# A change to a kernel

A Trainium2 kernel in raw Bass. Each change is traced through the code before it is run; then its result is given, and at the end why.

## The inputs

From the reference program:

~~~python
D_MODEL = 1024
BATCH = 1
SEQ = 1024
DEPTH = 2
DEC_BATCH = 8
DEC_SEQ = 8
PAST_LEN = 256
PAGE_SIZE = 128
N_A = DEPTH // 2
N_B = DEPTH - N_A
CONV_WIDTH = 3
WINDOWS = (128, 512, 2048)
DILATIONS = (1, 4, 16)
N_ATTN_GROUPS = 3
HEADS_PER_GROUP = 8
HEAD_DIM = D_MODEL // HEADS_PER_GROUP
N_KV_HEADS = HEADS_PER_GROUP
KV_WIDTH = N_KV_HEADS * HEAD_DIM
Q_WIDTH = N_ATTN_GROUPS * HEADS_PER_GROUP * HEAD_DIM
WINDOW_MAX = max(WINDOWS)
ROPE_THETA = 10000.0
MOE_GROUPS = 4
EXPERTS_PER_GROUP = 4
N_EXPERTS = MOE_GROUPS * EXPERTS_PER_GROUP
EXPERT_TOP_K = 2
D_EXPERT = D_MODEL // 2
EXPERT_BLOCK = 128
RMS_EPS = 1e-6
NEG_BIG = -1e30
kernel_name = 'yoco_shortconv_dilated_swa_hmoe_step'
_drawn_inputs = setup_inputs
def setup_inputs(seed: int = 0) -> dict:
    key = jax.random.key(seed)
    ks = jax.random.split(key, 24)
    def nrm(k, shape, scale):
        return jax.random.normal(k, shape, jnp.float32) * scale
    w_buf = min(WINDOW_MAX, PAST_LEN)
    return {
        'x_prompt': nrm(ks[0], (BATCH, SEQ, D_MODEL), 1.0),
        'x_sample': nrm(ks[1], (DEC_BATCH, DEC_SEQ, D_MODEL), 1.0),
        'cache_k': nrm(ks[2], (DEC_BATCH, w_buf, N_KV_HEADS, HEAD_DIM), 1.0),
        'cache_v': nrm(ks[3], (DEC_BATCH, w_buf, N_KV_HEADS, HEAD_DIM), 1.0),
        'state_conv': nrm(ks[4], (N_A, DEC_BATCH, CONV_WIDTH - 1, D_MODEL), 1.0),
        'norm_mix': 1.0 + nrm(ks[5], (DEPTH, D_MODEL), 0.02),
        'norm_ffn': 1.0 + nrm(ks[6], (DEPTH, D_MODEL), 0.02),
        'norm_kv': 1.0 + nrm(ks[7], (D_MODEL,), 0.02),
        'norm_final': 1.0 + nrm(ks[8], (D_MODEL,), 0.02),
        'conv_w_in': nrm(ks[9], (N_A, D_MODEL, 3 * D_MODEL), D_MODEL ** -0.5),
        'conv_kernel': nrm(ks[10], (N_A, CONV_WIDTH, D_MODEL), CONV_WIDTH ** -0.5),
        'conv_w_out': nrm(ks[11], (N_A, D_MODEL, D_MODEL), D_MODEL ** -0.5),
        'attn_w_q': nrm(ks[12], (N_B, D_MODEL, Q_WIDTH), D_MODEL ** -0.5),
        'attn_w_kv': nrm(ks[13], (D_MODEL, 2 * KV_WIDTH), D_MODEL ** -0.5),
        'attn_w_o': nrm(ks[14], (N_B, KV_WIDTH, D_MODEL), KV_WIDTH ** -0.5),
        'router_group_w': nrm(ks[15], (DEPTH, D_MODEL, MOE_GROUPS), D_MODEL ** -0.5),
        'router_group_b': nrm(ks[16], (DEPTH, MOE_GROUPS), 0.01),
        'router_expert_w': nrm(ks[17], (DEPTH, D_MODEL, N_EXPERTS), D_MODEL ** -0.5),
        'router_expert_b': nrm(ks[18], (DEPTH, N_EXPERTS), 0.01),
        'expert_w1': nrm(ks[19], (DEPTH, N_EXPERTS, D_MODEL, D_EXPERT), D_MODEL ** -0.5),
        'expert_w3': nrm(ks[20], (DEPTH, N_EXPERTS, D_MODEL, D_EXPERT), D_MODEL ** -0.5),
        'expert_w2': nrm(ks[21], (DEPTH, N_EXPERTS, D_EXPERT, D_MODEL), D_EXPERT ** -0.5),
    }
def setup_inputs(seed=0):
    import zlib
    import numpy as np
    out = dict(_drawn_inputs(seed))
    spreads = {}
    factors = {'norm_kv': 2.85, 'norm_final': 2.98, 'router_group_b': 3.779, 'router_expert_b': 3.31}
    for name, (base, spread) in spreads.items():
        noise = np.random.default_rng([zlib.crc32(name.encode()), seed]).standard_normal(out[name].shape)
        drawn = base * np.exp(spread * noise) if base else spread * noise
        out[name] = jnp.asarray(drawn.astype(out[name].dtype))
    for name, factor in factors.items():
        out[name] = (out[name] * factor).astype(out[name].dtype)
    return out
~~~

## The kernel

This version passes the check below. Parts that the changes do not touch are left out, as marked.

~~~python
import math
from contextlib import ExitStack
import numpy as np
import concourse.bass as bass
from concourse import mybir
F32 = mybir.dt.float32
F32R = mybir.dt.float32r
I32 = mybir.dt.int32
ALU = mybir.AluOpType
ACT = mybir.ActivationFunctionType
AX = mybir.AxisListType
D = 1024
SEQ = 1024
DEC_B, DEC_S = 8, 8
NSMP = DEC_B * DEC_S
NTOK = SEQ + NSMP
P = 128
TILES = (NTOK + P - 1) // P
NPAD = TILES * P
DK = D // P
PAST = 256
WINDOW_KEYS = 128
GROUPS = 3
HEADS = 8
HD = 128
NE = 16
# ... lines 27 to 32 left out
MBLK = (2 * NTOK + NE * (P - 1)) // P
# ... lines 34 to 37 left out
ROUTE = EG + NE
ONE = 1
def begin(eng, *sems):
    for s in sems:
        for one in s if isinstance(s, list) else [s]:
            eng.sem_inc(one, ONE)
# ... lines 44 to 53 left out
    def sb(self, name, shape, dt=F32):
        return self.stack.enter_context(self.nc.sbuf_tensor(self.tag + name, shape, dt))
# ... lines 56 to 59 left out
def stage_load(nc, G, A, W):
    S = G.sem
    W.x_ready = [S(f"ld_x{u}") for u in range(TILES // 3)]
    W.w_ready, c_ready, zeroed = S("ld_w"), S("ld_const"), S("ld_zeroed")
# ... lines 64 to 84 left out
def stage_norm(nc, G, tag, xh, xl, keep=None, W=None, early=None):
    S = G.sem
    squares, var_ok, root_ok, rstd_ok, rows_ok, tr_ok, high_ok, low_ok, kept, w_scaled, w_high = (
# ... lines 88 to 91 left out
    rows = c.sb("rows", [P, 3, D])
    SETS = TILES // 3
    junk = c.ps("junk", [P, 2, 512])
    tp = [c.ps(f"tp{u}", [P, DK, P]) for u in range(3)]
    parts = [slice(i * 3, i * 3 + 3) for i in range(SETS)] if W is not None else [slice(0, TILES)]
    with nc.Block() as block:
        if keep is not None:
            @block.sync
            def _(sp):
                to, source, sem = early
# ... lines 102 to 116 left out
        def _(act):
# ... lines 118 to 128 left out
            else:
                for i in range(SETS):
                    act.wait_ge(W.x_ready[i], (16 if i < SETS - 1 else 32) + ONE)
                    for t in range(i * 3, i * 3 + 3):
                        if t >= 1:
                            act.wait_ge(squares, t + ONE)
                        act.activation(junk[:, :, :].rearrange("p a n -> p (a n)"), G.h[:, t, :], ACT.Square,
                                       accum_out=G.ssq[:, t:t + 1]).then_inc(squares, 1)
# ... lines 137 to 145 left out
        def _(dve):
# ... lines 147 to 154 left out
            def low_part(t):
                dve.wait_ge(high_ok, t + 1 + ONE)
                dve.tensor_tensor(xl[:, :, t * P:(t + 1) * P], tp[t % 3][:, :, :], xh[:, :, t * P:(t + 1) * P].bitcast(F32),
                                  ALU.subtract).then_inc(low_ok, 1)
# ... lines 159 to 171 left out
        def _(pe):
            begin(pe, tr_ok)
            def transposes(t, u):
                pe.wait_ge(rows_ok, t + 1 + ONE)
                for k in range(DK):
                    mm = pe.transpose(tp[u][:, k, :], rows[:, u, k * P:(k + 1) * P], G.ident[:, :])
                mm.then_inc(tr_ok, 1)
# ... lines 179 to 185 left out
def stage_conv(nc, G, A, xh, xl, W, zT, w_out):
    S = G.sem
    w_ready = [S(f"cv_w_ready{u}") for u in range(2)]
    cb_ok, u_ok = ([S(f"cv_{n}{v}") for v in range(2)] for n in ("copied", "gated"))
    small_ready, scaled, high_ok, low_ok, prod_ok, chain, last_ok, stored, zero_ok, z_ok = (S("cv_" + n) for n in (
# ... lines 191 to 198 left out
    wh, wl = W.wh, W.wl
# ... lines 200 to 208 left out
    with nc.Block() as block:
# ... lines 210 to 236 left out
        def _(pool):
# ... lines 238 to 240 left out
            pool.memset(zT[:, :, NTOK:], 0.0).then_inc(zero_ok, 1)
            g = G.gcol[:, GAIN_MIX0, :].unsqueeze(2).to_broadcast([P, DK, 3 * P])
            def prepare(f, u, turn):
# ... lines 244 to 248 left out
                pool.tensor_tensor(wl[:, u], raw[u], wh[:, u].bitcast(F32), ALU.subtract).then_inc(low_ok, 1)
# ... lines 250 to 255 left out
        def _(pe):
            begin(pe, prod_ok)
            with pe.Fori(0, DK // 2) as i:
                for u in range(2):
                    pe.wait_ge(low_ok, i * 2 + u + ONE)
                    for n, (c0, cn) in enumerate(CHUNKS):
# ... lines 262 to 264 left out
                        for part in range(3):
                            for k in range(DK):
                                for q, (w, x) in enumerate(((wh, xh), (wh, xl), (wl, xh))):
                                    mm = pe.matmul(pp[part][m % 2][:, 0:cn], w[:, u, k, part, :], x[:, k, c0:c0 + cn],
                                                   start=(k == 0 and q == 0), stop=(k == DK - 1 and q == 2))
                        mm.then_inc(prod_ok, 1)
        @block.scalar
        def _(act):
            begin(act, cb_ok, high_ok)
            def high_part(f, u):
                act.wait_ge(scaled, f + ONE)
                act.activation(wh[:, u], raw[u], ACT.Copy).then_inc(high_ok, 1)
            def copies(i, u, n, c0, cn):
# ... lines 278 to 282 left out
                act.activation(csb[:, m % 2, 0:cn], pp[0][m % 2][:, 0:cn], ACT.Copy).then_inc(cb_ok[m % 2], 1)
# ... lines 284 to 295 left out
        def _(dve):
# ... lines 297 to 300 left out
            with dve.Fori(0, DK // 2) as i:
                for u in range(2):
# ... lines 303 to 306 left out
                    for n, (c0, cn) in enumerate(CHUNKS):
# ... lines 308 to 312 left out
                        if n == NC - 1:
                            up = dve.tensor_tensor(hist_view(u)[:, :, CONV - 1:],
                                                   q[:, w:cn].rearrange("p (b s) -> p b s", s=DEC_S),
                                                   cs[:, w:cn].rearrange("p (b s) -> p b s", s=DEC_S), ALU.mult)
                        up.then_inc(u_ok[m % 2], 1)
                    dve.wait_ge(u_ok[m % 2], i * NC + m // 2 + 1 + ONE)
                    dve.tensor_copy(last[:, bass.ds(f, 1), 0:CONV - 1], ub[:, u, SEQ:UW])
                    dve.tensor_copy(last[:, bass.ds(f, 1), CONV - 1:].rearrange("p a (b s) -> p (a b) s", s=CONV - 1),
                                    hist_view(u)[:, :, DEC_S:]).then_inc(last_ok, 1)
                    for j in range(CONV):
                        k = kc[:, bass.ds(f, 1), j]
                        for src, dst in (
                            (ub[:, u, j:j + SEQ], acc[:, 0:SEQ]),
                            (hist_view(u)[:, :, j:j + DEC_S], acc[:, SEQ:].rearrange("p (b s) -> p b s", s=DEC_S)),
                        ):
                            if j == 0:
                                op = dve.tensor_scalar(dst, src, k, None, ALU.mult)
                            else:
                                op = dve.scalar_tensor_tensor(out=dst, in0=src, scalar=k, in1=dst,
                                                              op0=ALU.mult, op1=ALU.add)
                            link(op)
                    assert link.n == LINKS
                    z = zT[:, bass.ds(f, 1), 0:NTOK].rearrange("p a n -> p (a n)")
                    dve.tensor_tensor(z, acc[:, :], z, ALU.mult).then_inc(z_ok, 1)
    c.close()
# ... lines 338 to 345 stand in the diff
    wl = c.sb("wl", [P, DK, D], F32R)
# ... lines 347 to 352 stand in the diff
        def _(sp):
            begin(sp, rest, x_ready)
            sp.dma_start(w.raw[:, w.early:, :], w.dram[:, w.early:, :]).then_inc(rest, 16)
            for who in range(2):
                sp.wait_ge(wl_ok[who], DK // 2 + ONE)
            sp.dma_start(G.h[:, 0:QT, :], A["x_prompt"].rearrange("b (t p) d -> p (b t) d", p=P)).then_inc(x_ready, 16)
            sp.dma_start(G.h[0:NSMP, QT, :], A["x_sample"].rearrange("b s d -> (b s) d")).then_inc(x_ready, 16)
        @block.gpsimd
        def _(pool):
            begin(pool, wl_ok[1], zeroed)
            for k in range(1, DK, 2):
                pool.wait_ge(wh_ok, k + 1 + ONE)
                pool.tensor_tensor(wl[:, k, :], w.raw[:, k, :], wh[:, k, :].bitcast(F32), ALU.subtract).then_inc(wl_ok[1], 1)
                pool.wait_ge(wl_ok[1], k // 2 + 1 + ONE)
            pool.memset(G.h[NSMP:P, QT, :], 0.0).then_inc(zeroed, 1)
# ... lines 368 to 439 stand in the diff
def halves(m, half):
    n = (DK, DK, DE // P)[m] // 2
    return slice(half * n, (half + 1) * n)
def stage_route(nc, G, A, tag, layer, R):
    S = G.sem
    scaled, gain_ready = S(f"{tag}_scaled"), S(f"{tag}_gain_ready")
    (var_ok, root_ok, rstd_ok, rows_ok, tr_ok, xt_ok, small_ready, logit_ok, bias_ok, chain, exp_in, exp_ok, both_ok,
     count_ok, hot_ok, tok_ok) = (S(f"{tag}_{n}") for n in (
         "var", "root", "rstd", "rows", "transposed", "xt", "small_ready", "logits", "biased", "chain", "exp_in",
         "exp", "both", "counted", "one_hot", "slot_tok"))
    stored = [S(f"{tag}_stored{u}") for u in range(3)]
    piece = S(f"{tag}_w_low_half")
    c = Ctx(nc, tag + "_")
    st = c.sb("stats", [P, 3, TILES])
    rows = c.sb("rows", [P, 3, D])
    xt = c.sb("xt", [P, 3, DK, P])
    wr = c.sb("wr", [P, DK, ROUTE])
    bias = c.sb("bias", [P, ROUTE])
    gain = c.sb("gain", [P, D])
    lg = c.sb("logits", [P, TILES, ROUTE])
    tp = [c.ps(f"tp{u}", [P, DK, P]) for u in range(3)]
    pl = [c.ps(f"pl{u}", [P, 512]) for u in range(2)]
    T = TILES
    e4 = c.sb("e4", [P, 6, T, EG])
# ... lines 464 to 471 left out
    ex = c.sb("ex", [P, 4, NE])
# ... lines 473 to 489 left out
    with nc.Block() as block:
        @block.sync
        def _(sp):
# ... lines 493 to 499 left out
            with sp.Fori(0, T // 3) as i:
                for u in range(3):
                    sp.wait_ge(rows_ok, i * 3 + u + 1 + ONE)
                    sp.dma_start(A["s_rows"][bass.ds((i * 3 + u) * P, P), :], rows[:, u, :]).then_inc(stored[u], 16)
# ... lines 504 to 511 left out
        def _(act):
# ... lines 513 to 515 left out
            def copy_out(t, u):
                act.wait_ge(tr_ok, t + 1 + ONE)
                act.activation(xt[:, u], tp[u][:, :, :], ACT.Copy).then_inc(xt_ok, 1)
# ... lines 519 to 524 left out
            def high(m):
                act.wait_ge(R.raw_ready[m], 16 + ONE)
                for half in range(2):
                    k = halves(m, half)
                    act.activation(R.wh[m][:, k, :], R.raw[m][:, k, :], ACT.Copy).then_inc(R.hi_ok[m], 1)
            high(0)
            act.wait_ge(exp_in, 1 + ONE)
            act.activation(exp_t[:, 1], exp_t[:, 0], ACT.Exp).then_inc(exp_ok, 1)
            act.wait_ge(exp_in, 2 + ONE)
            act.activation(e2, ge, ACT.Exp).then_inc(exp_ok, 1)
            high(1)
        @block.gpsimd
        def _(pool):
            begin(pool, R.lo_ok, piece)
            for m in range(2):
                for half in range(2):
                    k = halves(m, half)
                    pool.wait_ge(R.hi_ok[m], half + 1 + ONE)
# ... lines 543 to 551 left out
        def _(pe):
            begin(pe, tr_ok, logit_ok, count_ok, tok_ok)
            pe.wait_ge(small_ready, 16 * 5 + ONE)
            def transposes(t, u):
                pe.wait_ge(rows_ok, t + 1 + ONE)
                for k in range(DK):
                    mm = pe.transpose(tp[u][:, k, :], rows[:, u, k * P:(k + 1) * P], G.ident[:, :])
                mm.then_inc(tr_ok, 1)
            def logits(t, u):
                pe.wait_ge(xt_ok, t + 1 + ONE)
                pe.wait_ge(bias_ok, t + ONE)
                for k in range(DK):
                    mm = pe.matmul(pl[0][:, 0:ROUTE], xt[:, u, k, :], wr[:, k, :], start=(k == 0), stop=(k == DK - 1))
                mm.then_inc(logit_ok, 1)
# ... lines 566 to 579 left out
            for t in range(T):
                rows_in = P if t < T - 1 else NTOK - P * (T - 1)
                for k in range(2):
                    pe.wait_ge(hot_ok, n + 1 + ONE)
                    mm = pe.matmul(pl[1][:, 256:256 + MBLK], hr[0:rows_in, n % 2, :], hb[0:rows_in, n % 2, :],
                                   start=(n == 0), stop=(n == 2 * T - 1))
                    mm.then_inc(tok_ok, 1)
                    n += 1
        @block.vector
        def _(dve):
            dve.memset(ones[:, :], 1.0)
            begin(dve, var_ok, rstd_ok, rows_ok, scaled, bias_ok, exp_in, both_ok, hot_ok, chain)
            dve.tensor_scalar(st[:, 0, :], G.ssq[:, :], 1.0 / D, EPS, ALU.mult, ALU.add).then_inc(var_ok, 1)
# ... lines 593 to 595 left out
            def scale_rows(t, u):
                dve.tensor_scalar(rows[:, u, :], G.h[:, bass.ds(t, 1), :].rearrange("p a d -> p (a d)"),
                                  st[:, 2, bass.ds(t, 1)], None, ALU.mult).then_inc(scaled, 1)
                dve.wait_ge(scaled, t + 1 + ONE)
                dve.tensor_tensor(rows[:, u, :], rows[:, u, :], gain[:, :], ALU.mult).then_inc(rows_ok, 1)
            def add_bias(t):
                dve.wait_ge(logit_ok, t + 1 + ONE)
                dve.tensor_tensor(lg[:, bass.ds(t, 1), :].rearrange("p a n -> p (a n)"), pl[0][:, 0:ROUTE],
                                  bias[:, :], ALU.add).then_inc(bias_ok, 1)
# ... lines 605 to 689 left out
def stage_experts(nc, G, A, tag, layer, R):
    S = G.sem
# ... lines 692 to 700 left out
    HK = DE // P
    raw, raw_ready = R.raw, R.raw_ready
    wh = R.wh + [c.sb("wh_w2", [P, HK, D], F32R)]
    wl = R.wl + [c.sb("wl_w2", [P, HK, D], F32R)]
# ... lines 705 to 714 left out
    tp = c.ps("tp", [P, DK, P])
# ... lines 716 to 718 left out
    py = c.ps("py", [P, 2, 512])
# ... lines 720 to 915 left out
def stage_combine_out(nc, G, A, tag, R):
    S = G.sem
    got = [S(f"{tag}_gathered{u}") for u in range(3)]
    stored = [S(f"{tag}_stored{u}") for u in range(3)]
    first, done, sq, var_ok, root_ok, rstd_ok, out_ok, g_ready = (S(f"{tag}_{n}") for n in (
        "first", "added", "squares", "var", "root", "rstd", "out", "gain"))
    c = Ctx(nc, tag + "_")
    y = [[c.sb(f"y{u}{k}", [P, D]) for k in range(2)] for u in range(3)]
    junk = c.sb("junk", [P, 2, D])
    st = c.sb("stats", [P, 3, TILES])
    g = c.sb("gain", [P, D])
    rows = c.sb("rows", [P, 3, D])
    SETS = TILES // 3
    def rows_of(t):
        return P if t < TILES - 1 else NTOK - P * (TILES - 1)
# ... lines 931 to 993 left out
def layer_moe(nc, G, A, layer):
    R = Ctx(nc, f"moe{layer}_")
# ... lines 996 to 1002 left out
    R.wh, R.wl = ([X.sb(f"{part}_{m}", [P, DK, DE], F32R) for m in ("w1", "w3")] for part in ("high", "low"))
# ... lines 1004 to 1009 left out
def after(eng, sem, n):
    if n > 0:
        eng.wait_ge(sem, n)
# ... lines 1013 to 1015 left out
SMP_KEYS = PAST + NEWK
SLOTS = 1 + GROUPS
K_SLOT, Q_SLOT = 0, 1
QT = SEQ // P
PAIRS = 4
NSLOT = HEADS * SLOTS
class WeightRing:
    def __init__(self, G, c):
        S = G.sem
# ... lines 1025 to 1027 left out
        self.wh = c.sb("wh", [P, 2, DK, P], F32R)
        self.wl = c.sb("wl", [P, 2, DK, P], F32R)
# ... lines 1030 to 1041 left out
    def low(self, pool, q, to=None, high=None):
        pool.wait_ge(self.high_ok, q + 1)
        to = self.wl[:, q % 2] if to is None else to
        high = self.wh[:, q % 2] if high is None else high
        pool.tensor_tensor(to, self.raw[:, q % 2], high.bitcast(F32), ALU.subtract).then_inc(self.low_ok, 1)
def stage_values(nc, G, A, R, xh, xl, ring):
    S = G.sem
# ... lines 1049 to 1062 left out
    tp = [c.ps(f"tp{u}", [P, DK, P]) for u in range(2)]
    pv = [c.ps(f"pv{u}", [P, VH]) for u in range(4)]
    def rows_of(t):
        return P if t < TILES - 1 else NTOK - P * (TILES - 1)
    with nc.Block() as block:
# ... lines 1068 to 1114 left out
            def square(t):
                act.wait_ge(done, t + 1)
                act.activation(y[:, t % 2, 1, :], G.h[:, t, :], ACT.Square, accum_out=G.ssq[:, t:t + 1]).then_inc(sq, 1)
# ... lines 1118 to 1191 left out
        def _(pe):
            def transposes(t):
                pe.wait_ge(rows_ok, t + 1)
                after(pe, low_ok, t - 1)
                for k in range(DK):
                    mm = pe.transpose(tp[t % 2][:, k, :], y[:, t % 2, 0, k * P:(k + 1) * P], G.ident[:, :])
                mm.then_inc(tr_ok, 1)
            def values(i):
# ... lines 1200 to 1203 left out
                for k in range(DK):
# ... lines 1205 to 1208 left out
                    mm = pe.matmul(pv[i % 4][:, :], xh[:, k, rows], wvl[:, k, :], start=False, stop=(k == DK - 1))
# ... lines 1210 to 1237 left out
def stage_heads(nc, G, A, xh, xl, H, ring):
    S = G.sem
    c = H.c
    NC = len(CHUNKS)
    TL = group_tiles()
    NT = len(TL)
# ... lines 1244 to 1258 left out
    half = c.sb("half", [P, 384])
# ... lines 1260 to 1279 left out
    with nc.Block() as block:
        @block.sync
        def _(sp):
# ... lines 1283 to 1303 left out
            def rows_out(e, g):
# ... lines 1305 to 1310 left out
                og = A["s_og"][g, :, e, :]
# ... lines 1312 to 1326 left out
            for h in range(HEADS + 1):
# ... lines 1328 to 1344 left out
                if h == HEADS - 1:
                    sp.wait_ge(k_stored, 16 * (HEADS - 1))
                    sp.wait_ge(pv_ok, NSTEP * (HEADS - 1))
                    src = A["s_h"].rearrange("(t p) d -> p t d", p=P)
# ... lines 1349 to 1366 left out
        def _(pe):
            def project(x, part):
                q, n = divmod(x, NC)
                c0, cn = CHUNKS[n]
                if part == 0:
                    pe.wait_ge(ring.low_ok, q + 1)
                    after(pe, part_ok, x - 1)
                for k in PARTS[part]:
                    for m, (w, v) in enumerate(((ring.wh, xh), (ring.wh, xl), (ring.wl, xh))):
                        mm = pe.matmul(pj[x % 2][:, 0:cn], w[:, q % 2, k, :], v[:, k, c0:c0 + cn],
                                       start=(k == 0 and m == 0), stop=(k == DK - 1 and m == 2))
                if part == len(PARTS) - 1:
                    mm.then_inc(proj_ok, 1)
            def scores(e, a):
# ... lines 1381 to 1386 left out
                if a < NT:
                    g, t, rows, keys, _ = TL[a]
                    mm = pe.matmul(out[:, 0:width(a)], rows(hT[:, e % 2, Q_SLOT + g, :]), keys(kT), start=True, stop=True)
                else:
                    if a == NT:
                        pe.wait_ge(q_ok, (e + 1) * GROUPS)
# ... lines 1393 to 1397 left out
                    mm = pe.matmul(out[:, PAST:SMP_KEYS], qs[:, e % 2, b0:b0 + 4, :].rearrange("p b q -> p (b q)"), kT[:, SEQ:],
                                   start=True, stop=True)
                mm.then_inc(sc_ok, 1)
            def p_transposes(e, a):
                m = e * NSTEP + a
                pe.wait_ge(exp_ok, m + 1)
                after(pe, pt_ok, m - 1)
                for b in range(-(-width(a) // P)):
                    w = min(P, width(a) - b * P)
                    mm = pe.transpose(ppt[m % 2][0:w, b, :], pr[:, m % 3, b * P:b * P + w], G.ident[:, :])
                mm.then_inc(pt_ps, 1)
            def weighted(e, a):
# ... lines 1410 to 1415 left out
                if a < NT:
# ... lines 1417 to 1419 left out
                    for b, key in enumerate(keys):
                        mm = pe.matmul(out, pt[:, m % 3, b, :], vb[:, g, key, :], start=(b == 0), stop=(b == len(keys) - 1))
                else:
# ... lines 1423 to 1425 left out
                    for j in range(4):
                        for k in range(PAST // P):
                            mm = pe.matmul(out[32 * j:32 * j + 32, :], pt[:, m % 3, k, 32 * j:32 * j + 32],
                                           vc[:, (a - NT) * 4 + j, k, :], start=False, stop=(k == PAST // P - 1),
                                           skip_group_check=True)
                mm.then_inc(pv_ok, 1)
# ... lines 1432 to 1441 left out
        def _(act):
            def high_part(q):
                if q < NSLOT:
                    act.wait_ge(ring.scaled, q + 1)
                    act.wait_ge(proj_ok, (q - 1) * NC)
                    act.activation(ring.wh[:, q % 2], ring.raw[:, q % 2], ACT.Copy).then_inc(ring.high_ok, 1)
                else:
                    act.wait_ge(ring.ready[q % 2], 16 * (q // 2 + 1))
                    act.wait_ge(proj_ok, NSLOT * NC)
                    act.activation(H.wh[:, q - NSLOT, :], ring.raw[:, q % 2].rearrange("p k n -> p (k n)"), ACT.Copy)\
                        .then_inc(ring.high_ok, 1)
            def exp(e, a):
                m = e * NSTEP + a
                act.wait_ge(masked, m + 1)
                after(act, pt_ps, m - 2)
                act.activation(pr[:, m % 3, 0:width(a)], sc[:, m % 2, 0:width(a)], ACT.Exp, bias=stat(a, 0), scale=-1.0,
                               accum_out=stat(a, 1)).then_inc(exp_ok, 1)
# ... lines 1459 to 1467 left out
            def evict(e, b):
                act.wait_ge(pv_ok, e * NSTEP + min((b + 1) * PAIRS, NSTEP))
                bank = po[(e * NBATCH + b) % 2]
                if b < NBATCH - 1:
                    g, t = TL[b * PAIRS][:2]
                    act.activation(ob[:, g, t:t + PAIRS, 0:HD], bank[:, :].rearrange("p (t c) -> p t c", c=HD),
                                   ACT.Copy).then_inc(ev_ok, 1)
# ... lines 1475 to 1493 left out
        def _(dve):
            dve.wait_ge(table_ready, 16 * 5)
            HALF = HD // 2
            def rope(x):
# ... lines 1498 to 1506 left out
                dve.tensor_tensor(half[0:HALF, 0:cn], bank[HALF:, 0:cn], sin[HALF:, c0:c0 + cn], ALU.mult)
                dve.tensor_tensor(half[HALF:, 0:cn], bank[0:HALF, 0:cn], sin[0:HALF, c0:c0 + cn], ALU.mult).then_inc(part_ok, 1)
                dve.wait_ge(part_ok, x + 1)
                dve.tensor_tensor(dst, dst, half[:, 0:cn], ALU.add).then_inc(rope_ok, 1)
                if s != K_SLOT and n == NC - 1:
                    dve.wait_ge(rope_ok, x + 1)
                    dve.tensor_copy(qs[:, h % 2, :, (s - Q_SLOT) * DEC_S:(s - Q_SLOT + 1) * DEC_S],
                                    hT[:, h % 2, s, SEQ:].rearrange("p (b n) -> p b n", n=DEC_S)).then_inc(q_ok, 1)
            def mask(e, a):
                m = e * NSTEP + a
                w = width(a)
                if a < NT:
                    g, t = TL[a][:2]
                    add = pair[:, :] if g == 2 else band[:, 2 * P - w:]
                else:
                    g, t, add = GROUPS, a - NT, smask[:, a - NT, :]
                dve.wait_ge(sc_ok, m + 1)
                after(dve, exp_ok, m - 1)
                if t == 0:
                    after(dve, o_stored[g], (16, 32, 16, 32)[g] * e)
                dve.sem_inc(passed, 1)
                dve.tensor_tensor_reduce(out=sc[:, m % 2, 0:w], in0=psc[m % 2][:, 0:w], in1=add, scale=-SCALE, scalar=3.0e38,
                                         op0=ALU.add, op1=ALU.min, accum_out=stat(a, 0)).then_inc(masked, 1)
            for h in range(HEADS + 1):
                for w in range(WIN):
                    if h < HEADS and w % len(PARTS) == len(PARTS) - 1:
                        rope(h * SLOTS * NC + w // len(PARTS))
                    if h >= 1 and 0 <= w - 1 < NSTEP:
                        mask(h - 1, w - 1)
# ... lines 1536 to 1543 stand in the diff
    df = c.sb("df", [P, 2, GROUPS, HEADS])
    ex = c.sb("ex", [P, 2, GROUPS, HEADS])
    den = c.sb("den", [P, 2, 3, HEADS])
    orow = c.sb("orow", [P, 2, HEADS, HD])
    term = c.sb("term", [P, HEADS, HD])
    oh = c.sb("oh", [P, 2, HEADS, P], F32R)
    ol = c.sb("ol", [P, 2, HEADS, P], F32R)
# ... lines 1551 to 1591 stand in the diff
                        link(dve.tensor_tensor(orow[0:n, u], og[0:n, u, g, :, 0:HD], w, ALU.mult))
                    else:
                        link(dve.tensor_tensor(term[0:n], og[0:n, u, g, :, 0:HD], w, ALU.mult))
                        add = dve.tensor_tensor(orow[0:n, u], orow[0:n, u], term[0:n], ALU.add)
                        if g == 1:
# ... lines 1597 to 1613 stand in the diff
            for t in range(2, TILES):
                merge(t)
                low_part(t - 1)
                finish(t - 2)
            low_part(TILES - 1)
            finish(TILES - 2)
# ... lines 1620 to 1642 stand in the diff
            for t in range(TILES):
                if t + 1 < TILES:
                    transposes(t + 1)
# ... lines 1646 to 1663 stand in the diff
            high_part(0)
            for t in range(2, TILES):
                exp(t)
                high_part(t - 1)
                square(t - 2)
            high_part(TILES - 1)
            square(TILES - 2)
            square(TILES - 1)
    c.close()
def layer_attention(nc, G, A, R):
    H = Ctx(nc, "la_")
    ring = WeightRing(G, H)
    wide = Ctx(nc, "lb_")
    xh = wide.sb("xh", [P, DK, NPAD], F32R)
    xl = wide.sb("xl", [P, DK, NPAD], F32R)
    wide.close()
    late = Ctx(nc, "lo_")
    H.wh = late.sb("wh", [P, HEADS, D], F32R)
    H.wl = late.sb("wl", [P, HEADS, D], F32R)
    late.close()
    room = Ctx(nc, "lr_")
    room.sb("room", [P, 2 * DK * NPAD])
    H.h_ready = [G.sem(f"h_ready{n}") for n in range(2)]
    H.low_ok = ring.low_ok
    stage_values(nc, G, A, R, xh, xl, ring)
    H.c = Ctx(nc, "hd_")
    H.cos = H.c.sb("cos", [P, NTOK])
    H.sin = H.c.sb("sin", [P, NTOK])
    H.band = H.c.sb("band", [P, 2 * P])
    H.pair = H.c.sb("pair", [P, P])
    H.smask = H.c.sb("smask", [P, 2, SMP_KEYS])
# ... lines 1695 to 1699 left out
def build(nc, A):
    G = Ctx(nc)
    sems = []
    def new_sem(name):
        sems.append(nc.alloc_semaphore(name))
# ... lines 1705 to 1709 left out
    G.sem = new_sem
    G.h = G.sb("h", [P, TILES, D])
    G.ssq = G.sb("ssq", [P, TILES])
    G.ident = G.sb("ident", [P, P])
    G.gcol = G.sb("gcol", [P, N_GAINS, DK])
    layer_conv(nc, G, A)
    R = layer_moe(nc, G, A, 0)
# ... lines 1717 to 1719 left out
    R = layer_moe(nc, G, A, 1)
# ... lines 1721 to 1724 left out
def layer_conv(nc, G, A):
    c = Ctx(nc, "lc_")
    zT = c.sb("zT", [P, DK, NPAD])
    cx = Ctx(nc, "lx_")
    W = cx
    W.wh = cx.sb("wh", [P, 2, DK, 3, P], F32R)
    W.wl = cx.sb("wl", [P, 2, DK, 3, P], F32R)
# ... lines 1732 to 1751 left out
def _constants(np):
    f = np.float32
    half = HD // 2
# ... lines 1755 to 1763 left out
    row = np.arange(P)
# ... lines 1765 to 1791 left out
def kernel(**inputs):
# ... lines 1793 to 1815 left out
    A = {}
    for name, a in arrays.items():
        A[name] = nc.dram_tensor("in_" + name, a.shape, _mybir.dt.from_np(a.dtype), kind="ExternalInput").ap()
    for name, shape in _OUTS.items():
        A[name] = nc.dram_tensor("out_" + name, shape, _mybir.dt.float32, kind="ExternalOutput").ap()
    A["s_rows"] = nc.dram_tensor("s_rows", (NPAD, D), _mybir.dt.float32).ap()
    A["s_h"] = nc.dram_tensor("s_h", (NPAD, D), _mybir.dt.float32).ap()
    A["s_ys"] = nc.dram_tensor("s_ys", (MBLK * P, D), _mybir.dt.float32).ap()
    A["s_og"] = nc.dram_tensor("s_og", (GROUPS, SEQ, HEADS, HD + 2), _mybir.dt.float32).ap()
# ... lines 1825 to 1836 left out
~~~

## The check

Each version is built for the chip and then run in the instruction-level simulator with its race detector on. The run must end, and the outputs must be finite and agree with the reference within bounds. A version can fail by a data race, a semaphore race, a deadlock, NaN or inf, wrong values, a read of memory that it has not written, or a refusal by the build. The simulator fills memory that was never written with NaN and refuses most reads of bytes that still belong to an earlier tile.

## Change 1, to the kernel above

~~~diff
--- before.py
+++ after.py
@@ -338,8 +338,10 @@
 def stage_project(nc, G, A, tag, zT, w):
     S = G.sem
     wl_ok = [S(f"{tag}_w_low_{who}") for who in ("vector", "pool")]
-    rest, wh_ok, zh_ok, zl_ok, prod, added, sq, zeroed = (S(f"{tag}_{n}") for n in (
-        "rest", "w_high", "z_high", "z_low", "product", "added", "squares", "zeroed"))
+    rest, wh_ok, zh_ok, zl_ok, prod, added, sq, zeroed, upper_ok, lower_ok = (S(f"{tag}_{n}") for n in (
+        "rest", "w_high", "z_high", "z_low", "product", "added", "squares", "zeroed", "tail_upper", "tail_lower"))
+    TAIL = NTOK - P * (TILES - 1)
+    ORDER = list(range(TILES - 2)) + [TILES - 1, TILES - 2]
     x_ready = S(f"{tag}_x_ready")
     c = Ctx(nc, tag + "_")
     wh = c.sb("wh", [P, DK, D], F32R)
@@ -347,6 +349,7 @@
     zh = c.sb("zh", [P, 3, DK, P], F32R)
     zl = c.sb("zl", [P, 3, DK, P], F32R)
     junk = c.sb("junk", [P, D])
+    tail = c.sb("tail", [TAIL, 2, 512])
     py = [c.ps(f"py{u}", [P, 2, 512]) for u in range(3)]
     with nc.Block() as block:
         @block.sync
@@ -368,72 +371,87 @@
         @block.tensor
         def _(pe):
             begin(pe, prod)
-            def project(t, u):
-                pe.wait_ge(zl_ok, t + 1 + ONE)
+            def project(n):
+                t, u = ORDER[n], n % 3
+                pe.wait_ge(zl_ok, n + 1 + ONE)
+                if n >= 3:
+                    pe.wait_ge(added, n - 2 + ONE)
+                terms = ((zh, wh), (zl, wh), (zh, wl)) if t < TILES - 1 else ((zh, wh), (zh, wl))
                 for half in range(2):
                     cols = slice(half * 512, (half + 1) * 512)
                     for k in range(DK):
-                        if half == 0:
+                        if half == 0 and n == 0:
                             pe.wait_ge(wl_ok[k % 2], k // 2 + 1 + ONE)
-                        for q, (a, b) in enumerate(((zh, wh), (zl, wh), (zh, wl))):
+                        for q, (a, b) in enumerate(terms):
                             mm = pe.matmul(py[u][:, half, :], a[:, u, k, :], b[:, k, cols],
-                                           start=(k == 0 and q == 0), stop=(k == DK - 1 and q == 2))
+                                           start=(k == 0 and q == 0), stop=(k == DK - 1 and q == len(terms) - 1))
                 mm.then_inc(prod, 1)
-            for u in range(3):
-                project(u, u)
-            with pe.Fori(0, TILES // 3 - 1) as i:
-                for u in range(3):
-                    pe.wait_ge(added, i * 3 + u + 1 + ONE)
-                    project(i * 3 + u + 3, u)
+            for n in range(TILES):
+                project(n)
         @block.vector
         def _(dve):
-            begin(dve, added, zl_ok, wl_ok[0])
-            def low_part(t, u):
-                dve.wait_ge(zh_ok, t + 1 + ONE)
-                dve.tensor_tensor(zl[:, u], zT[:, :, bass.ds(t * P, P)], zh[:, u].bitcast(F32), ALU.subtract).then_inc(zl_ok, 1)
-            def finish(t, u):
-                dve.wait_ge(prod, t + 1 + ONE)
-                row = G.h[:, bass.ds(t, 1), :].rearrange("p a d -> p (a d)")
-                dve.tensor_tensor(row, py[u][:, :, :].rearrange("p a n -> p (a n)"), row, ALU.add).then_inc(added, 1)
-            low_part(0, 0)
+            begin(dve, added, zl_ok, wl_ok[0], upper_ok)
+            def low_part(n):
+                t, u = ORDER[n], n % 3
+                dve.wait_ge(zh_ok, n + 1 + ONE)
+                if t < TILES - 1:
+                    dve.tensor_tensor(zl[:, u], zT[:, :, t * P:(t + 1) * P], zh[:, u].bitcast(F32), ALU.subtract).then_inc(zl_ok, 1)
+                else:
+                    dve.tensor_tensor(zh[:, u, :, TAIL:], zT[:, :, t * P:NTOK], zh[:, u, :, 0:TAIL].bitcast(F32), ALU.subtract)\
+                        .then_inc(zl_ok, 1)
+            def finish(n):
+                t, u = ORDER[n], n % 3
+                dve.wait_ge(prod, n + 1 + ONE)
+                product = py[u][:, :, :].rearrange("p a n -> p (a n)")
+                if t < TILES - 1:
+                    dve.tensor_tensor(G.h[:, t, :], product, G.h[:, t, :], ALU.add).then_inc(added, 1)
+                    return
+                row = G.h[0:TAIL, t, :]
+                dve.tensor_tensor(row, product[0:TAIL], row, ALU.add).then_inc(upper_ok, 1)
+                dve.wait_ge(upper_ok, 1 + ONE)
+                dve.wait_ge(lower_ok, 1 + ONE)
+                dve.tensor_tensor(row, tail[:, :, :].rearrange("p a n -> p (a n)"), row, ALU.add).then_inc(added, 1)
+            low_part(0)
             for k in range(0, DK, 2):
                 dve.wait_ge(wh_ok, k + 1 + ONE)
                 dve.tensor_tensor(wl[:, k, :], w.raw[:, k, :], wh[:, k, :].bitcast(F32), ALU.subtract).then_inc(wl_ok[0], 1)
-            for u in range(1, 3):
-                low_part(u, u)
+            low_part(1)
+            low_part(2)
             dve.wait_ge(x_ready, 32 + ONE)
             dve.wait_ge(zeroed, 1 + ONE)
-            with dve.Fori(0, TILES // 3 - 1) as i:
-                for u in range(3):
-                    finish(i * 3 + u, u)
-                    low_part(i * 3 + u + 3, u)
-            for t in range(TILES - 3, TILES):
-                finish(t, t % 3)
+            for n in range(TILES):
+                finish(n)
+                if n + 3 < TILES:
+                    low_part(n + 3)
         @block.scalar
         def _(act):
-            begin(act, wh_ok, zh_ok, sq)
-            def high_part(t, u):
-                act.activation(zh[:, u], zT[:, :, bass.ds(t * P, P)], ACT.Copy).then_inc(zh_ok, 1)
-            def square(t):
-                act.wait_ge(added, t + 1 + ONE)
-                act.wait_ge(sq, t + ONE)
-                act.activation(junk[:, :], G.h[:, bass.ds(t, 1), :], ACT.Square,
-                               accum_out=G.ssq[:, bass.ds(t, 1)]).then_inc(sq, 1)
-            high_part(0, 0)
+            begin(act, wh_ok, zh_ok, sq, lower_ok)
+            def high_part(n):
+                t, u = ORDER[n], n % 3
+                if n >= 3:
+                    act.wait_ge(prod, n - 2 + ONE)
+                c1 = min((t + 1) * P, NTOK)
+                act.activation(zh[:, u, :, 0:c1 - t * P], zT[:, :, t * P:c1], ACT.Copy).then_inc(zh_ok, 1)
+            def square(n):
+                t, u = ORDER[n], n % 3
+                if t == TILES - 1:
+                    act.wait_ge(prod, n + 1 + ONE)
+                    act.activation(tail[:, :, :], py[u][TAIL:2 * TAIL, :, :], ACT.Copy).then_inc(lower_ok, 1)
+                act.wait_ge(added, n + 1 + ONE)
+                act.wait_ge(sq, n + ONE)
+                act.activation(junk[:, :], G.h[:, t, :], ACT.Square, accum_out=G.ssq[:, t:t + 1]).then_inc(sq, 1)
+            high_part(0)
             act.wait_ge(w.ready, 32 + ONE)
             for k in range(DK):
                 if k == w.early:
                     act.wait_ge(rest, 16 + ONE)
                 act.activation(wh[:, k, :], w.raw[:, k, :], ACT.Copy).then_inc(wh_ok, 1)
-            for u in range(1, 3):
-                high_part(u, u)
-            with act.Fori(0, TILES // 3 - 1) as i:
-                for u in range(3):
-                    act.wait_ge(prod, i * 3 + u + 1 + ONE)
-                    high_part(i * 3 + u + 3, u)
-                    square(i * 3 + u)
-            for t in range(TILES - 3, TILES):
-                square(t)
+            for n in range(TILES):
+                if n < 2:
+                    high_part(n + 1)
+                if n + 3 < TILES:
+                    high_part(n + 3)
+                square(n)
     c.close()
 def expert_weights(A, layer, m):
     return A[("expert_w1", "expert_w3", "expert_w2")[m]][layer].rearrange("e (k p) n -> e p k n", p=P)
@@ -1536,8 +1554,11 @@
 def stage_merge(nc, G, A, H):
     S = G.sem
     og_ready = [S(f"mg_rows_ready{u}") for u in range(2)]
-    diff_ok, exp_ok, chain, rows_ok, tr_ok, oh_ok, ol_ok, prod, added, sq = (S("mg_" + n) for n in (
-        "diff", "exp", "chain", "rows", "transposed", "o_high", "o_low", "product", "added", "squares"))
+    diff_ok, exp_ok, chain, rows_ok, tr_ok, oh_ok, ol_ok, prod, added, sq, upper_ok, lower_ok = (S("mg_" + n) for n in (
+        "diff", "exp", "chain", "rows", "transposed", "o_high", "o_low", "product", "added", "squares", "tail_upper",
+        "tail_lower"))
+    TAIL = NTOK - P * (TILES - 1)
+    ORDER = list(range(TILES - 2)) + [TILES - 1, TILES - 2]
     c = Ctx(nc, "mg_")
     wh, wl = H.wh, H.wl
     og = c.sb("og", [P, 2, GROUPS, HEADS, HD + 2])
@@ -1551,41 +1572,43 @@
     tp = [c.ps(f"tp{u}", [P, HEADS, P]) for u in range(2)]
     py = [c.ps(f"py{u}", [P, 2, 512]) for u in range(2)]
     junk = c.sb("junk", [P, D])
+    tail = c.sb("tail", [TAIL, 2, 512])
     def rows_of(t):
         return P if t < TILES - 1 else NTOK - P * (TILES - 1)
     with nc.Block() as block:
         @block.sync
         def _(sp):
-            for t in range(TILES):
-                after(sp, rows_ok, t - 1)
+            for m, t in enumerate(ORDER):
+                after(sp, rows_ok, m - 1)
                 for g in range(GROUPS):
                     if t < QT:
-                        sp.dma_start(og[:, t % 2, g], A["s_og"][g, t * P:(t + 1) * P]).then_inc(og_ready[t % 2], 16)
+                        sp.dma_start(og[:, m % 2, g], A["s_og"][g, t * P:(t + 1) * P]).then_inc(og_ready[m % 2], 16)
                     else:
                         src = A["s_os"].rearrange("t (j g n) h c -> g (t j) n (h c)", j=4, g=4)[g]
                         for b in range(DEC_B):
-                            sp.dma_start(og[b * DEC_S:(b + 1) * DEC_S, t % 2, g].rearrange("p h c -> p (h c)"), src[b])\
-                                .then_inc(og_ready[t % 2], 16)
+                            sp.dma_start(og[b * DEC_S:(b + 1) * DEC_S, m % 2, g].rearrange("p h c -> p (h c)"), src[b])\
+                                .then_inc(og_ready[m % 2], 16)
         @block.vector
         def _(dve):
             link = Chain(dve, chain, -ONE)
-            def merge(t):
-                u, n = t % 2, rows_of(t)
+            def merge(m):
+                t = ORDER[m]
+                u, n = m % 2, rows_of(t)
                 nmax = og[0:n, u, :, :, HD]
                 low, dn, rc = (den[0:n, u, i] for i in range(3))
-                loads = (t // 2 + 1) * GROUPS if t < QT else t // 2 * GROUPS + GROUPS * DEC_B
+                loads = sum(GROUPS if tile < QT else GROUPS * DEC_B for tile in ORDER[u:m + 1:2])
                 dve.wait_ge(og_ready[u], 16 * loads)
                 link(dve.tensor_tensor(low, nmax[:, 0], nmax[:, 1], ALU.min))
                 link(dve.tensor_tensor(low, low, nmax[:, 2], ALU.min))
                 dve.tensor_tensor(df[0:n, u], low.unsqueeze(1).to_broadcast([n, GROUPS, HEADS]), nmax,
                                   ALU.subtract).then_inc(diff_ok, 1)
-                dve.wait_ge(exp_ok, t + 1)
+                dve.wait_ge(exp_ok, m + 1)
                 link(dve.tensor_tensor(df[0:n, u], ex[0:n, u], og[0:n, u, :, :, HD + 1], ALU.mult))
                 link(dve.tensor_tensor(dn, df[0:n, u, 0], df[0:n, u, 1], ALU.add))
                 link(dve.tensor_tensor(dn, dn, df[0:n, u, 2], ALU.add))
                 link(dve.reciprocal(rc, dn))
                 link(dve.tensor_tensor(ex[0:n, u], ex[0:n, u], rc.unsqueeze(1).to_broadcast([n, GROUPS, HEADS]), ALU.mult))
-                after(dve, tr_ok, t - 1)
+                after(dve, tr_ok, m - 1)
                 for g in range(GROUPS):
                     w = ex[0:n, u, g].unsqueeze(2).to_broadcast([n, HEADS, HD])
                     if g == 0:
@@ -1597,17 +1620,28 @@
                             link(add)
                         else:
                             add.then_inc(rows_ok, 1)
-            def low_part(t):
-                u, n = t % 2, rows_of(t)
-                dve.wait_ge(oh_ok, t + 1)
-                dve.tensor_tensor(ol[:, u, :, 0:n], tp[u][:, :, 0:n], oh[:, u, :, 0:n].bitcast(F32), ALU.subtract).then_inc(ol_ok, 1)
-            def finish(t):
+            def low_part(m):
+                t = ORDER[m]
+                u, n = m % 2, rows_of(t)
+                dve.wait_ge(oh_ok, m + 1)
+                to = ol[:, u] if t < TILES - 1 else oh[:, u, :, TAIL:]
+                dve.tensor_tensor(to, tp[u][:, :, 0:n], oh[:, u, :, 0:n].bitcast(F32), ALU.subtract).then_inc(ol_ok, 1)
+            def finish(m):
+                t = ORDER[m]
                 n = rows_of(t)
-                dve.wait_ge(prod, t + 1)
-                if t in (0, 4):
-                    dve.wait_ge(H.h_ready[t // 4], 16)
+                dve.wait_ge(prod, m + 1)
+                if m == 0:
+                    dve.wait_ge(H.h_ready[0], 16)
+                if m == 4:
+                    dve.wait_ge(H.h_ready[1], 16)
                 row = G.h[0:n, t, :]
-                dve.tensor_tensor(row, py[t % 2][0:n].rearrange("p a n -> p (a n)"), row, ALU.add).then_inc(added, 1)
+                add = dve.tensor_tensor(row, py[m % 2][0:n].rearrange("p a n -> p (a n)"), row, ALU.add)
+                if t == TILES - 1:
+                    add.then_inc(upper_ok, 1)
+                    dve.wait_ge(upper_ok, 1)
+                    dve.wait_ge(lower_ok, 1)
+                    add = dve.tensor_tensor(row, tail[:, :, :].rearrange("p a n -> p (a n)"), row, ALU.add)
+                add.then_inc(added, 1)
             merge(0)
             merge(1)
             low_part(0)
@@ -1620,23 +1654,24 @@
             finish(TILES - 1)
         @block.tensor
         def _(pe):
-            def transposes(t):
-                u, n = t % 2, rows_of(t)
-                pe.wait_ge(rows_ok, t + 1)
-                after(pe, ol_ok, t - 1)
+            def transposes(m):
+                u, n = m % 2, rows_of(ORDER[m])
+                pe.wait_ge(rows_ok, m + 1)
+                after(pe, ol_ok, m - 1)
                 for k in range(HEADS):
                     mm = pe.transpose(tp[u][:, k, 0:n], orow[0:n, u, k, :], G.ident[0:n, 0:n])
                 mm.then_inc(tr_ok, 1)
-            def project(t):
-                u, n = t % 2, rows_of(t)
-                pe.wait_ge(ol_ok, t + 1)
-                after(pe, added, t - 1)
+            def project(m):
+                u = m % 2
+                pe.wait_ge(ol_ok, m + 1)
+                after(pe, added, m - 1)
+                pairs = ((oh, wh), (ol, wh), (oh, wl)) if ORDER[m] < TILES - 1 else ((oh, wh), (oh, wl))
                 for half in range(2):
                     cols = slice(half * 512, (half + 1) * 512)
-                    terms = [(k, a, b) for k in range(HEADS) for a, b in ((oh, wh), (ol, wh), (oh, wl))]
-                    for m, (k, a, b) in enumerate(terms):
-                        mm = pe.matmul(py[u][0:n, half, :], a[:, u, k, 0:n], b[:, k, cols],
-                                       start=(m == 0), stop=(m == len(terms) - 1))
+                    terms = [(k, a, b) for k in range(HEADS) for a, b in pairs]
+                    for n, (k, a, b) in enumerate(terms):
+                        mm = pe.matmul(py[u][:, half, :], a[:, u, k, :], b[:, k, cols],
+                                       start=(n == 0), stop=(n == len(terms) - 1))
                 mm.then_inc(prod, 1)
             pe.wait_ge(H.low_ok, NSLOT + DK)
             transposes(0)
@@ -1646,18 +1681,22 @@
                 project(t)
         @block.scalar
         def _(act):
-            def exp(t):
-                n = rows_of(t)
-                act.wait_ge(diff_ok, t + 1)
-                act.activation(ex[0:n, t % 2], df[0:n, t % 2], ACT.Exp).then_inc(exp_ok, 1)
-            def high_part(t):
-                n = rows_of(t)
-                act.wait_ge(tr_ok, t + 1)
-                after(act, prod, t - 1)
-                act.activation(oh[:, t % 2, :, 0:n], tp[t % 2][:, :, 0:n], ACT.Copy).then_inc(oh_ok, 1)
-            def square(t):
-                act.wait_ge(added, t + 1)
-                after(act, sq, t)
+            def exp(m):
+                n = rows_of(ORDER[m])
+                act.wait_ge(diff_ok, m + 1)
+                act.activation(ex[0:n, m % 2], df[0:n, m % 2], ACT.Exp).then_inc(exp_ok, 1)
+            def high_part(m):
+                n = rows_of(ORDER[m])
+                act.wait_ge(tr_ok, m + 1)
+                after(act, prod, m - 1)
+                act.activation(oh[:, m % 2, :, 0:n], tp[m % 2][:, :, 0:n], ACT.Copy).then_inc(oh_ok, 1)
+            def square(m):
+                t = ORDER[m]
+                if t == TILES - 1:
+                    act.wait_ge(prod, m + 1)
+                    act.activation(tail[:, :, :], py[m % 2][TAIL:2 * TAIL, :, :], ACT.Copy).then_inc(lower_ok, 1)
+                act.wait_ge(added, m + 1)
+                after(act, sq, m)
                 act.activation(junk[:, :], G.h[:, t, :], ACT.Square, accum_out=G.ssq[:, t:t + 1]).then_inc(sq, 1)
             exp(0)
             exp(1)
~~~

### Trace

1. The diff in order.
 - `stage_project` setup: new semaphores `upper_ok`, `lower_ok`; `TAIL` = 1088 - 1024 = 64; `ORDER` = [0,1,2,3,4,5,6,8,7]; new SBUF `tail` [64, 2, 512].
 - Project PE: static loop over n, slot u = n % 3; the tail tile drops its `zl` term and uses all 128 columns of `zh`.
 - Project DVE: the tail's low part goes to `zh[:, u, :, 64:]`; `finish` adds rows 0..63, then `tail`.
 - Project ACT: `high_part(n)` with its own `prod` wait, `square(n)` with the tail copy out of `py`, and a rewritten issue loop.
 - `stage_merge`: the same tail packing in `oh`, slots by m % 2, new load counts, `tail`, and the two semaphores.

2. Arithmetic of the tail. The stationary columns 0..63 hold the high part and 64..127 the low part. Two terms give rows 0..63 = high·wh + high·wl and rows 64..127 = low·wh + low·wl. Their sum is the old product plus a tiny low·low term. `start` falls at q == 0 and `stop` at `len(terms) - 1` = 1, so the group is closed properly. The values are right.

3. Are the operands legal? ACT reads `py[u][TAIL:2 * TAIL, :, :]`, partitions 64..127, and writes `tail` on 0..63, both quadrant starts. The final DVE add has `tail` and `row` both starting at partition 0, so its SBUF inputs share a quadrant. Legal.

4. Do ACT and DVE collide in PSUM on the tail? After `prod`, DVE reads `py[1][0:64]` while ACT reads `py[1][64:128]`, in the same two banks. The Trainium skill's PSUM page says accesses in different quadrants of one bank may coincide, measured clean. Quadrants 0-1 against 2-3 are disjoint, and both engines only read. That closes it.

5. Who writes `G.h[64:128, 8]` before `square` reads it? Pool's `pool.memset(G.h[NSMP:P, QT, :], 0.0)` does, DVE waits `zeroed` before any `finish`, and ACT waits `added`. Ordered through DVE.

6. Semaphore counts on the tail, n = 7. `lower_ok` starts at 1 through `begin(act, ...)`, rises to 2 on the copy, and DVE waits 1 + ONE = 2. `upper_ok` is likewise 2. `added` rises once per `finish`, so the later waits count correctly. PE's `project(7)` waits `added` at 5 + ONE, so `finish(4)` has released `py[1]`. Could it deadlock? ACT reaches the copy after `square(6)`, which needs `finish(6)`, already issued ahead of `finish(7)` on DVE. No cycle there.

7. Now the ACT issue loop of project, run by hand. Before the loop come `high_part(0)` and the eight `wh` copies. The loop is:
 `if n < 2: high_part(n + 1)`, then `if n + 3 < TILES: high_part(n + 3)`, then `square(n)`.
 - n = 0: `high_part(1)`, `high_part(3)`, `square(0)`.
 - n = 1: `high_part(2)`, `high_part(4)`, `square(1)`.
 - n = 2: `high_part(5)`, `square(2)`.
 - n = 5: `high_part(8)`, `square(5)`; n = 8: `square(8)` only.
 The order of high parts is therefore 0, 1, 3, 2, 4, 5, 6, 7, 8. The removed code issued 1 and 2 before the loop.

8. Does a count on `zh_ok` still name the right tile? Without `ONE`, the counts are: tile 0 gives 1, tile 1 gives 2, tile 3 gives 3, tile 2 gives 4. DVE's `low_part(2)` waits `dve.wait_ge(zh_ok, n + 1 + ONE)`, that is the third increment. That increment belongs to `high_part(3)`, which writes slot 0. Slot 2 of `zh` has not been written in this stage.

9. Could another wait hold `low_part(2)` until `high_part(2)`?
 - DVE's order is `low_part(0)`, the even `wl` pieces, `low_part(1)`, `low_part(2)`, the `x_ready` and `zeroed` waits, then `finish(0)`.
 - ACT issues `high_part(2)` after `square(0)`, and `square(0)` waits `added` at 0 + 1 + ONE. Only `finish(0)` supplies that, and it stands after `low_part(2)` on DVE.
 - So `high_part(2)` always follows `low_part(2)`; the reverse cannot happen.
 Does it hang instead? `high_part(3)` waits `prod` at 1 + ONE, met by `project(0)`, which needs `zl_ok` from `low_part(0)` and the `wl` pieces. All can arrive, so the third increment comes and `low_part(2)` goes on.

10. What does `low_part(2)` then read? It computes `zT[:, :, 256:384]` minus `zh[:, 2].bitcast(F32)`. `zh` is allocated in this stage by `c.sb("zh", ...)`, and slot 2's first writer is `high_part(2)`. The operand is either never-written NaN bytes or bytes left by an earlier stage's tensor at that address. Which one depends on addresses that are not shown. Either way it is a read before the first write, on every schedule.

11. Later consequences. `project(2)` waits only the third `zl_ok` increment, so PE reads `zh[:, 2]` with nothing ordering it against ACT's `high_part(2)`: a data race. `zl` of tile 2 also holds garbage, so rows 256..383 would be wrong. From tile 4 on, the counts agree again.

12. Merge, briefly. The loop of ACT is not reordered: `exp(t)`, `high_part(t - 1)`, `square(t - 2)`. Load counts: m = 7, u = 1 covers tiles 1, 3, 5, 8, or 9 + 24 = 33; m = 8, u = 0 covers 0, 2, 4, 6, 7, or 15. Both match the DMAs. `finish(7)` waits `lower_ok` from `square(7)`, which follows `high_part(8)`, and that needs only `tr_ok` 9 and `prod` 7. No fault found here.

13. Space. `tail` adds 4096 bytes. In project the large visible tensors are `h` 36864, `zT` 36864, `wh` and `wl` 65536, `zh` and `zl` 24576, `junk` and `tail` 8192. The size of `w.raw` is in left-out lines, so the total cannot be formed.

14. Weighing. The read of unwritten `zh[:, 2]` by `low_part(2)` is certain and precedes both the race between PE and ACT and any wrong output. The forecast is a refusal at that read; the race is the second possibility, should the old bytes be accepted.

Verdict before the run: it reads memory that it has not written, or goes out of bounds (chance of passing: 3 in 100).

### Result

The version read memory that it had not written, or went out of bounds.

~~~text
RuntimeError: Attempt to read data for sbuf tensor po_zh (id: 24) accessed memory that's potentially conflicting with
  - lx_xh (line 55, 
~~~

## Trying a fix

Steps 7 to 10 found this fault: `po_zh` in the message is the `zh` whose slot 2 `low_part(2)` reads early, and `lx_xh` is the older tensor at its bytes; the message is cut there. ACT must issue high parts 1 and 2 before the loop.

~~~diff
--- before.py
+++ after.py
@@ -447,7 +447,7 @@
                     act.wait_ge(rest, 16 + ONE)
                 act.activation(wh[:, k, :], w.raw[:, k, :], ACT.Copy).then_inc(wh_ok, 1)
+            high_part(1)
+            high_part(2)
             for n in range(TILES):
-                if n < 2:
-                    high_part(n + 1)
                 if n + 3 < TILES:
                     high_part(n + 3)
~~~

High parts now issue in the order 0 to 8, so every `zh_ok` count names its own tile, and `low_part(2)` waits for slot 2. Neither moved call waits for `prod`, so no cycle is added; `high_part(3)` still waits for `project(0)`. Space and increments are unchanged. The remaining risk is a fault in the tail packing of `stage_project` or `stage_merge` that the early stop hid; their counts and slot reuse hold when recounted. Chance of passing: 90 in 100.

The patched version passed the check.

The run confirms that the stage passes once the order is 0 to 8, though the patched version was not run on a chip. The patch cures the fault; it takes back only the merging of high parts 1 and 2 into the loop, and the static loops and the tail packing stay. "ACT must issue high parts 1 and 2 before the loop" is too strong: the first trip would do, if both precede `high_part(3)` and `square(0)`. The merge hunk was run only as part of this version, not alone.

## Why change 1 failed

The rule comes from the code: a count on `zh_ok` says how many high parts are done, not which, so ACT must issue them in the order of n that DVE counts. Before the change, `for u in range(1, 3): high_part(u, u)` ahead of the loop kept that order.

A chip would meet the fault too (not run): the code makes DVE subtract stale bytes, and `project(2)` reads `zh[:, 2]` unordered against `high_part(2)`.

The trace in hindsight. The forecast was right. Steps 7 to 10 decided it: the issue order run by hand, the third increment traced to `high_part(3)`, and the check that `finish(0)` keeps `high_part(2)` behind `low_part(2)`.

Step 10 left open whether slot 2 held never-written bytes or an earlier tensor's; the message settles it as an earlier tensor's. The race of step 11, between PE and `high_part(2)`, was not reached by the run; the patched version lacks it, since the third count now means tile 2. The passing run also agrees, in the simulator, with the tail packing, the waits and the merge counts of steps 2, 3, 5, 6 and 12. Step 13 could not form a total because the size of `w.raw` is left out; the passing build settles that it fits.

To carry over. When a change can alter the order in which a producer issues the work that a semaphore counts, as merging a prologue into its loop did here, write out the producer's issue order and match each increment to the tile that the consumer's count assumes.
